# Reordering of work around the attention loop, the merge and the first expert block on the scalar, tensor and vector engines

A Trainium2 kernel in raw Bass, reviewed for correctness before it was run.

## The reference

~~~python
import jax, jax.numpy as jnp
from jax import lax
import numpy as np
D_MODEL = 1024
BATCH = 1
SEQ = 128
DEPTH = 1
DEC_BATCH = 1
DEC_SEQ = 256
PAST_LEN = 128
GRID_W = 64
N_HEADS_A = 8
HEAD_DIM_A = 64
D_ATT = N_HEADS_A * HEAD_DIM_A
KH_MAX = 8
KW = 16
Q_BLOCK = 128
D_RNN = 512
N_RG_BLOCKS = 8
RG_BLOCK = D_RNN // N_RG_BLOCKS
CONV_W = 4
CONV_PAD = (2, 1)
RG_C = 8.0
N_EXPERTS = 64
TOP_K = 8
N_GROUPS = 8
TOPK_GROUP = 4
D_EXPERT = 256
D_SHARED = 256
ROUTED_SCALE = 2.5
N_MOD = 6
EPS = 1e-6
NEG = -1e30
D_IN = 3 * D_ATT + 2 * D_RNN + 2 * D_MODEL
SPLITS = (D_ATT, 2 * D_ATT, 3 * D_ATT, 3 * D_ATT + D_RNN, 3 * D_ATT + 2 * D_RNN, 3 * D_ATT + 2 * D_RNN + D_MODEL)
kernel_name = "hybrid_natten_rglru_moe_diffusion_step"
def rmsnorm(x, g):
    xf = x.astype(jnp.float32)
    y = xf * lax.rsqrt(jnp.mean(xf * xf, axis=-1, keepdims=True) + EPS)
    return (y * g.astype(jnp.float32)).astype(x.dtype)
def adaln(cvec, w, b):
    m = jax.nn.silu(cvec) @ w + b
    return m.reshape(cvec.shape[0], N_MOD, D_MODEL)
def modulate(h, m, i):
    return h * (1.0 + m[:, i + 1][:, None, :]) + m[:, i][:, None, :]
def dwconv(x, w, b):
    y = lax.conv_general_dilated(x, w[:, None, :], window_strides=(1,), padding=[CONV_PAD],
                                 dimension_numbers=('NWC', 'WIO', 'NWC'), feature_group_count=D_RNN)
    return y + b
def _lin_combine(e1, e2):
    a1, b1 = e1
    a2, b2 = e2
    return a1 * a2, a2 * b1 + b2
def rglru(xc, wa, ba, wx, bx, lam, h0, reverse):
    B, T, _ = xc.shape
    xb = xc.reshape(B, T, N_RG_BLOCKS, RG_BLOCK)
    r = jax.nn.sigmoid((jnp.einsum('btnd,nde->btne', xb, wa).reshape(B, T, D_RNN) + ba).astype(jnp.float32))
    i = jax.nn.sigmoid((jnp.einsum('btnd,nde->btne', xb, wx).reshape(B, T, D_RNN) + bx).astype(jnp.float32))
    log_a = -RG_C * r * jax.nn.softplus(-lam.astype(jnp.float32))
    a = jnp.exp(log_a)
    u = jnp.sqrt(jnp.maximum(1.0 - jnp.exp(2.0 * log_a), 0.0)) * (i * xc.astype(jnp.float32))
    if reverse:
        a, u = jnp.flip(a, 1), jnp.flip(u, 1)
    a_cum, u_cum = lax.associative_scan(_lin_combine, (a, u), axis=1)
    h = a_cum * h0.astype(jnp.float32)[:, None, :] + u_cum
    h_last = h[:, -1]
    if reverse:
        h = jnp.flip(h, 1)
    return h.astype(xc.dtype), h_last.astype(xc.dtype)
def rg_branch(xr, yg, conv_w, conv_b, rg_wa, rg_ba, rg_wx, rg_bx, rg_lam, h0_f, h0_b):
    xc = dwconv(xr, conv_w, conv_b)
    hf, hf_last = rglru(xc, rg_wa[0], rg_ba[0], rg_wx[0], rg_bx[0], rg_lam[0], h0_f, False)
    hb, hb_last = rglru(xc, rg_wa[1], rg_ba[1], rg_wx[1], rg_bx[1], rg_lam[1], h0_b, True)
    return (hf + hb) * jax.nn.gelu(yg), hf_last, hb_last
def merge(o_a, o_b, ga, gb, w_pa, w_pb, w_out):
    return (jax.nn.sigmoid(ga) * (o_a @ w_pa) + jax.nn.sigmoid(gb) * (o_b @ w_pb)) @ w_out
def ctx_attention(q, k, v):
    B, S, H, dh = q.shape
    nb = S // Q_BLOCK
    qb = q.reshape(B, nb, Q_BLOCK, H, dh).transpose(1, 0, 2, 3, 4)
    scale = HEAD_DIM_A ** -0.5
    def block(qi):
        s = jnp.einsum('bqhd,bshd->bhqs', qi, k).astype(jnp.float32) * scale
        p = jax.nn.softmax(s, axis=-1).astype(v.dtype)
        return jnp.einsum('bhqs,bshd->bqhd', p, v)
    o = lax.map(block, qb)
    return o.transpose(1, 0, 2, 3, 4).reshape(B, S, H * dh)
def na_attention(q, k, v, k_ctx, v_ctx, rpb):
    B, T, H, dh = q.shape
    rows = T // GRID_W
    kh = min(KH_MAX, rows)
    qg = q.reshape(B, rows, GRID_W, H, dh)
    kg = k.reshape(B, rows, GRID_W, H, dh)
    vg = v.reshape(B, rows, GRID_W, H, dh)
    r = jnp.arange(rows)
    row_idx = jnp.clip(r - kh // 2, 0, rows - kh)[:, None] + jnp.arange(kh)[None, :]
    k_rows = kg[:, row_idx]
    v_rows = vg[:, row_idx]
    w = jnp.arange(GRID_W)
    col_start = jnp.clip(w - KW // 2, 0, GRID_W - KW)
    col_in = (w[None, :] >= col_start[:, None]) & (w[None, :] < col_start[:, None] + KW)
    drow = row_idx - r[:, None] + (KH_MAX - 1)
    dcol = jnp.clip(w[None, :] - w[:, None], -(KW - 1), KW - 1) + (KW - 1)
    bias = rpb[:, drow[:, None, :, None], dcol[None, :, None, :]]
    scale = HEAD_DIM_A ** -0.5
    s_loc = jnp.einsum('brwhd,brjkhd->bhrwjk', qg, k_rows).astype(jnp.float32) * scale + bias[None].astype(jnp.float32)
    s_loc = jnp.where(col_in[:, None, :], s_loc, NEG)
    s_ctx = jnp.einsum('brwhd,bshd->bhrws', qg, k_ctx).astype(jnp.float32) * scale
    n_loc = kh * GRID_W
    s = jnp.concatenate([s_loc.reshape(B, H, rows, GRID_W, n_loc), s_ctx], axis=-1)
    p = jax.nn.softmax(s, axis=-1).astype(v.dtype)
    p_loc = p[..., :n_loc].reshape(B, H, rows, GRID_W, kh, GRID_W)
    p_ctx = p[..., n_loc:]
    o = jnp.einsum('bhrwjk,brjkhd->brwhd', p_loc, v_rows) + jnp.einsum('bhrws,bshd->brwhd', p_ctx, v_ctx)
    return o.reshape(B, T, H * dh)
def mixer_context(h, w_in, conv_w, conv_b, rg_wa, rg_ba, rg_wx, rg_bx, rg_lam, w_pa, w_pb, w_out):
    B, S, _ = h.shape
    q, k, v, xr, yg, ga, gb = jnp.split(h @ w_in, SPLITS, axis=-1)
    q = q.reshape(B, S, N_HEADS_A, HEAD_DIM_A)
    k = k.reshape(B, S, N_HEADS_A, HEAD_DIM_A)
    v = v.reshape(B, S, N_HEADS_A, HEAD_DIM_A)
    o_a = ctx_attention(q, k, v)
    h0 = jnp.zeros((B, D_RNN), h.dtype)
    o_b, hf, hb = rg_branch(xr, yg, conv_w, conv_b, rg_wa, rg_ba, rg_wx, rg_bx, rg_lam, h0, h0)
    return merge(o_a, o_b, ga, gb, w_pa, w_pb, w_out), k, v, hf, hb
def mixer_latent(h, k_ctx, v_ctx, h0_f, h0_b, rpb, w_in, conv_w, conv_b, rg_wa, rg_ba, rg_wx, rg_bx, rg_lam, w_pa, w_pb, w_out):
    B, T, _ = h.shape
    q, k, v, xr, yg, ga, gb = jnp.split(h @ w_in, SPLITS, axis=-1)
    q = q.reshape(B, T, N_HEADS_A, HEAD_DIM_A)
    k = k.reshape(B, T, N_HEADS_A, HEAD_DIM_A)
    v = v.reshape(B, T, N_HEADS_A, HEAD_DIM_A)
    o_a = na_attention(q, k, v, k_ctx, v_ctx, rpb)
    o_b, _, _ = rg_branch(xr, yg, conv_w, conv_b, rg_wa, rg_ba, rg_wx, rg_bx, rg_lam, h0_f, h0_b)
    return merge(o_a, o_b, ga, gb, w_pa, w_pb, w_out)
def moe(h, w_router, b_router, w_gate_e, w_up_e, w_down_e, w_gate_s, w_up_s, w_down_s):
    B, T, D = h.shape
    t = h.reshape(B * T, D)
    n = t.shape[0]
    s = jax.nn.sigmoid((t @ w_router).astype(jnp.float32))
    sb = s + b_router.astype(jnp.float32)
    grp = sb.reshape(n, N_GROUPS, N_EXPERTS // N_GROUPS)
    gscore = lax.top_k(grp, 2)[0].sum(-1)
    _, gidx = lax.top_k(gscore, TOPK_GROUP)
    gmask = jax.nn.one_hot(gidx, N_GROUPS, dtype=jnp.float32).sum(1) > 0
    emask = jnp.repeat(gmask, N_EXPERTS // N_GROUPS, axis=1)
    _, idx = lax.top_k(jnp.where(emask, sb, NEG), TOP_K)
    wk = jnp.take_along_axis(s, idx, axis=-1)
    wk = wk / jnp.sum(wk, axis=-1, keepdims=True) * ROUTED_SCALE
    gates = jnp.einsum('nk,nke->ne', wk, jax.nn.one_hot(idx, N_EXPERTS, dtype=jnp.float32)).astype(t.dtype)
    act = jax.nn.silu(jnp.einsum('nd,edf->nef', t, w_gate_e)) * jnp.einsum('nd,edf->nef', t, w_up_e) * gates[:, :, None]
    routed = jnp.einsum('nef,efd->nd', act, w_down_e)
    shared = (jax.nn.silu(t @ w_gate_s) * (t @ w_up_s)) @ w_down_s
    return (routed + shared).reshape(B, T, D)
def setup_inputs(seed: int = 0) -> dict:
    key = jax.random.key(seed)
    ks = jax.random.split(key, 40)
    def nrm(k, shape, scale):
        return jax.random.normal(k, shape, jnp.float32) * scale
    u = jax.random.uniform(ks[20], (DEPTH, 2, D_RNN), jnp.float32, minval=0.9, maxval=0.999)
    a0 = u ** (1.0 / RG_C)
    rg_lam = jnp.log(a0) - jnp.log1p(-a0)
    return {
        "x_prompt": nrm(ks[0], (BATCH, SEQ, D_MODEL), 1.0),
        "x_sample": nrm(ks[1], (DEC_BATCH, DEC_SEQ, D_MODEL), 1.0),
        "cache_k": nrm(ks[2], (DEC_BATCH, DEPTH, PAST_LEN, N_HEADS_A, HEAD_DIM_A), 1.0),
        "cache_v": nrm(ks[3], (DEC_BATCH, DEPTH, PAST_LEN, N_HEADS_A, HEAD_DIM_A), 1.0),
        "state_h_fwd": nrm(ks[4], (DEC_BATCH, DEPTH, D_RNN), 0.5),
        "state_h_bwd": nrm(ks[5], (DEC_BATCH, DEPTH, D_RNN), 0.5),
        "c": nrm(ks[6], (DEC_BATCH, D_MODEL), 1.0),
        "c_ctx": nrm(ks[7], (D_MODEL,), 1.0),
        "norm1_g": 1.0 + nrm(ks[8], (DEPTH, D_MODEL), 0.05),
        "norm2_g": 1.0 + nrm(ks[9], (DEPTH, D_MODEL), 0.05),
        "final_g": 1.0 + nrm(ks[10], (D_MODEL,), 0.05),
        "w_ada": nrm(ks[11], (DEPTH, D_MODEL, N_MOD * D_MODEL), 0.5 * D_MODEL ** -0.5),
        "b_ada": nrm(ks[12], (DEPTH, N_MOD * D_MODEL), 0.02),
        "w_in": nrm(ks[13], (DEPTH, D_MODEL, D_IN), D_MODEL ** -0.5),
        "rpb": nrm(ks[14], (DEPTH, N_HEADS_A, 2 * KH_MAX - 1, 2 * KW - 1), 0.5),
        "conv_w": nrm(ks[15], (DEPTH, CONV_W, D_RNN), CONV_W ** -0.5),
        "conv_b": nrm(ks[16], (DEPTH, D_RNN), 0.02),
        "rg_wa": nrm(ks[17], (DEPTH, 2, N_RG_BLOCKS, RG_BLOCK, RG_BLOCK), RG_BLOCK ** -0.5),
        "rg_ba": nrm(ks[18], (DEPTH, 2, D_RNN), 0.02),
        "rg_wx": nrm(ks[19], (DEPTH, 2, N_RG_BLOCKS, RG_BLOCK, RG_BLOCK), RG_BLOCK ** -0.5),
        "rg_bx": nrm(ks[21], (DEPTH, 2, D_RNN), 0.02),
        "rg_lam": rg_lam,
        "w_pa": nrm(ks[22], (DEPTH, D_ATT, D_MODEL), D_ATT ** -0.5),
        "w_pb": nrm(ks[23], (DEPTH, D_RNN, D_MODEL), D_RNN ** -0.5),
        "w_out": nrm(ks[24], (DEPTH, D_MODEL, D_MODEL), D_MODEL ** -0.5),
        "w_router": nrm(ks[25], (DEPTH, D_MODEL, N_EXPERTS), D_MODEL ** -0.5),
        "b_router": nrm(ks[26], (DEPTH, N_EXPERTS), 0.01),
        "w_gate_e": nrm(ks[27], (DEPTH, N_EXPERTS, D_MODEL, D_EXPERT), D_MODEL ** -0.5),
        "w_up_e": nrm(ks[28], (DEPTH, N_EXPERTS, D_MODEL, D_EXPERT), D_MODEL ** -0.5),
        "w_down_e": nrm(ks[29], (DEPTH, N_EXPERTS, D_EXPERT, D_MODEL), D_EXPERT ** -0.5),
        "w_gate_s": nrm(ks[30], (DEPTH, D_MODEL, D_SHARED), D_MODEL ** -0.5),
        "w_up_s": nrm(ks[31], (DEPTH, D_MODEL, D_SHARED), D_MODEL ** -0.5),
        "w_down_s": nrm(ks[32], (DEPTH, D_SHARED, D_MODEL), D_SHARED ** -0.5),
    }
def reference(x_prompt, x_sample, cache_k, cache_v, state_h_fwd, state_h_bwd, c, c_ctx,
              norm1_g, norm2_g, final_g, w_ada, b_ada, w_in, rpb, conv_w, conv_b,
              rg_wa, rg_ba, rg_wx, rg_bx, rg_lam, w_pa, w_pb, w_out,
              w_router, b_router, w_gate_e, w_up_e, w_down_e, w_gate_s, w_up_s, w_down_s):
    x_ctx = x_prompt
    x_lat = x_sample
    new_k, new_v, new_hf, new_hb = [], [], [], []
    for l in range(DEPTH):
        mix_w = (w_in[l], conv_w[l], conv_b[l], rg_wa[l], rg_ba[l], rg_wx[l], rg_bx[l], rg_lam[l],
                 w_pa[l], w_pb[l], w_out[l])
        moe_w = (w_router[l], b_router[l], w_gate_e[l], w_up_e[l], w_down_e[l],
                 w_gate_s[l], w_up_s[l], w_down_s[l])
        m = adaln(c_ctx[None, :], w_ada[l], b_ada[l])
        h = modulate(rmsnorm(x_ctx, norm1_g[l]), m, 0)
        o, kc, vc, hf, hb = mixer_context(h, *mix_w)
        x_ctx = x_ctx + m[:, 2][:, None, :] * o
        h = modulate(rmsnorm(x_ctx, norm2_g[l]), m, 3)
        x_ctx = x_ctx + m[:, 5][:, None, :] * moe(h, *moe_w)
        new_k.append(kc)
        new_v.append(vc)
        new_hf.append(hf)
        new_hb.append(hb)
        m = adaln(c, w_ada[l], b_ada[l])
        h = modulate(rmsnorm(x_lat, norm1_g[l]), m, 0)
        o = mixer_latent(h, cache_k[:, l], cache_v[:, l], state_h_fwd[:, l], state_h_bwd[:, l], rpb[l], *mix_w)
        x_lat = x_lat + m[:, 2][:, None, :] * o
        h = modulate(rmsnorm(x_lat, norm2_g[l]), m, 3)
        x_lat = x_lat + m[:, 5][:, None, :] * moe(h, *moe_w)
    y_prompt = rmsnorm(x_ctx, final_g)
    y_sample = rmsnorm(x_lat, final_g)
    return (y_prompt, y_sample, jnp.stack(new_k, axis=1), jnp.stack(new_v, axis=1),
            jnp.stack(new_hf, axis=1), jnp.stack(new_hb, axis=1))
_drawn_inputs = setup_inputs
def setup_inputs(seed=0):
    import zlib
    import numpy as np
    out = dict(_drawn_inputs(seed))
    spreads = {}
    factors = {'rpb': 3.898, 'rg_ba': 7.392, 'rg_bx': 6.679, 'cache_k': 4.194, 'cache_v': 3.262}
    for name, (base, spread) in spreads.items():
        noise = np.random.default_rng([zlib.crc32(name.encode()), seed]).standard_normal(out[name].shape)
        drawn = base * np.exp(spread * noise) if base else spread * noise
        out[name] = __import__('jax').numpy.asarray(drawn.astype(out[name].dtype))
    for name, factor in factors.items():
        out[name] = (out[name] * factor).astype(out[name].dtype)
    return out
~~~

## The kernel before

This version passed the check below.

Parts that the change does not touch are left out, as marked.

~~~python
from contextlib import ExitStack
import concourse.bass as bass
from concourse import mybir
F32 = mybir.dt.float32
BF16 = mybir.dt.bfloat16
I32 = mybir.dt.int32
F32R = mybir.dt.float32r
ALU = mybir.AluOpType
ACT = mybir.ActivationFunctionType
AX = mybir.AxisListType.X
P = 128
D = 1024
KD = D // P
NCTX, NLAT = 128, 256
NTOK = NCTX + NLAT
TT = NTOK // P
H, DH = 8, 64
DATT = H * DH
GW = 64
KH, KW = 8, 16
DRNN = 512
CT = DRNN // P
NE, TOPK, NG = 64, 8, 8
GE = NE // NG
FE = 256
EPS = 1e-6
RG_C = 8.0
SCALED = 2.5
BIG = 1e30
CAP = P
HALF = P // 2
ORDER0, ORDER = "HHHHLLLLLL", "HLLHLHLLHL"
NGRP, EPG, BPG = 4, 16, 10
NPASS_BLK = NGRP * BPG
MAXPASS = 4
RING = 5
UN = BPG
NK = 3
NBLK = NPASS_BLK * MAXPASS
NSIDE = 2 * NPASS_BLK
FIXED = 4
PLACED = (0, 2, 4, 5, 7)
SCATTERED = BPG - len(PLACED)
FIRST_PLACED = (BPG - 3, BPG - 2)
ENDING = (0, 2, BPG - 3, BPG - 2, BPG - 1)
HEAVY = 16
EMPTY = 1024
MARK = 4096.0
TABLES = 3 + 7
RC = 387
LAT0 = 131
NTAB = NBLK + 4
NVEC = 52
LOWEST = -3.0e38
CH = 256
QW = 32
NQ = P // QW
MODS = (0, 1, 3, 4, 2, 5)
NADA = 4 * len(MODS)
NPAIR = H // 2
NSTEP = 3 * NPAIR
def hybrid_step(nc, x_prompt, x_sample, cache_k, cache_v, state_f, state_b, c, c_ctx,
# ... lines 63 to 67 left out
    with ctx:
        KB = 1024
        arena = ctx.enter_context(nc.sbuf_tensor("arena", [P, 207 * 256 + 160], F32))
# ... lines 71 to 73 left out
        def sem(name):
            return ctx.enter_context(nc.semaphore(name))
        bank = [ctx.enter_context(nc.psum_tensor(f"bank{i}", [P, 512], F32)) for i in range(8)]
# ... lines 77 to 126 left out
        EX = 44
        SLOTS, HIGHS = 4, 2
# ... lines 129 to 254 left out
        rpb_dram = nc.dram_tensor("rpb_dram", (7 * H, GW * P), F32, kind="Internal").ap()
        h2_dram = nc.dram_tensor("h2_dram", (NTOK, D), F32, kind="Internal").ap()
        y_dram = nc.dram_tensor("y_dram", (2 * NTOK, D), F32, kind="Internal").ap()
# ... lines 258 to 274 left out
        VALUE_BANK = (2, 3, 1)
        through = {j: n + 1 for n, (j, m) in enumerate(project_of)}
        NPROJ, FIRST_G = len(project_of), through[5]
# ... lines 278 to 285 left out
        S = {n: sem(n) for n in """added cond_loaded vec_loaded cache_loaded bias_loaded block_loaded
# ... lines 287 to 327 left out
        FIRST_SHARED = 5
        SHARED_BANK = (2, 3, 5)
        SPREAD_TURN = 4
# ... lines 331 to 335 left out
        FIRST_FOUR = heavy_places(ORDER0)
# ... lines 337 to 394 left out
        def low_step(i):
            last = 2 * KD * (i - 11)
            s = [s for s in range(NSTEP) if parts_through(s) >= last][0]
            return s if s >= NPAIR and last - parts_through(s - 1) <= 4 else s + 1
        def parts_through(s):
            return 8 * (s + 1) if s < NPAIR else 8 * NPAIR + 12 * (s + 1 - NPAIR)
        def half_rows(h):
# ... lines 402 to 405 left out
        def _(sp):
# ... lines 407 to 436 left out
            for t in range(TT):
                src = x_prompt[0] if t == 0 else x_sample[0, (t - 1) * P:t * P, :]
                sp.dma_start(x_sb[:, t, :], src).then_inc(rows_loaded[t], 16)
            for n in range(len(chunks)):
                load_weights(n)
# ... lines 442 to 463 left out
            def expert_at(n):
                return bass.ds(sp.value_load(seq_expert[0:1, n], min_val=0, max_val=NE - 1), 1)
            sp.wait_ge(S["o_evac"], NSTEP)
            for g, w in enumerate((w_gate_s, w_up_s)):
                sp.dma_start(shared_gu[:, 2048 * g:2048 * g + 2048], w[0].rearrange("(p k) n -> p (k n)", k=KD)).then_inc(S["shared_loaded"], 16)
            sp.wait_ge(S["out_mm"], 12)
            for n, x in enumerate(FIRST_FOUR):
# ... lines 471 to 474 left out
                load_dn(x, None, slice(n, n + 1))
            sp.wait_ge(S["passes_ready"], 1)
            passes = sp.value_load(more_i[0:1, 0:1], min_val=0, max_val=MAXPASS - 1) + 1
            late = []
            for u in range(BPG):
# ... lines 480 to 486 left out
                late = now
            sp.wait_ge(S["passes_ready"], 2)
            with sp.Fori(1, passes * NGRP) as b:
                late = [(x, expert_at(bass.ds(b * EPG + (x - EPG), 1))) for x in turns[False][-1]]
                for u in range(BPG):
# ... lines 492 to 496 left out
                    late = now
            sp.wait_ge(S["added"], scatters_ahead(passes * NGRP - 1, UN - 1, True))
            sp.sem_inc(S["sp_turn"], 1)
            sp.wait_ge(S["dn_used"], (passes * NGRP - 1) * EPG + (turns[False][UN - 3][-1] + 1))
            sp.sem_inc(S["sp_turn"], 1)
            for t in range(TT):
# ... lines 503 to 511 left out
        def _(pool):
# ... lines 513 to 522 left out
            pool.memset(minus_half[:, :], -0.5).then_inc(S["consts"], 1)
            pool.memset(quarter[:, :], 0.25).then_inc(S["consts"], 1)
            pool.memset(one[:, :], 1.0).then_inc(S["consts"], 1)
            pool.memset(block_w[:, :, :, :, :], 0.0).then_inc(S["zero_filled"], 1)
# ... lines 527 to 691 left out
            gather(1, 1)
            pool.wait_ge(S["passes_ready"], 1)
            passes = pool.value_load(more_i[0:1, 0:1], min_val=0, max_val=MAXPASS - 1) + 1
            block_turn(0, True)
# ... lines 696 to 700 left out
        def _(act):
# ... lines 702 to 735 left out
            act.wait_ge(S["soft_step"], 1)
            act.activation(abs_lam[:, :], abs_lam[:, :], ACT.Exp, scale=-1.0).then_inc(S["soft_step"], 1)
            act.wait_ge(S["soft_step"], 2)
            act.wait_ge(S["consts"], 3)
            act.activation(softplus[:, :], abs_lam[:, :], ACT.Ln, bias=one[:, 0:1]).then_inc(S["soft_step"], 1)
            def evacuate(n):
                act.wait_ge(S["w_mm"], n + 1)
                src = bank[2 + n % 2]
                j, m = project_of[n]
                if j == 4:
                    act.sem_inc(S["w_evac"], 1)
                    return
                if j < 2:
                    ins = act.activation(q_t[:, 2 * j + m, :], src[:, 0:NTOK], ACT.Copy, scale=DH ** -0.5)
                elif j < 4:
                    ins = act.activation(k_t[:, 2 * (j - 2) + m, :], src[:, 0:NTOK], ACT.Copy)
                elif j < 6:
                    ins = act.activation(v_sb[:, m, :], bank[VALUE_BANK[m]][:, :], ACT.Copy)
                elif j < 8:
                    t = 2 * (j - 6) + m
                    if t == 0:
                        act.wait_ge(S["zero_filled"], 6)
                    act.activation(xr_pad[:, t, 2:2 + NCTX], src[:, 0:NCTX], ACT.Copy)
                    ins = act.activation(xr_pad[:, t, LAT0 + 2:LAT0 + 2 + NLAT], src[:, NCTX:NTOK], ACT.Copy)
                elif j < 10:
                    ins = act.activation(yg[:, 2 * (j - 8) + m, :], src[:, 0:NTOK], ACT.Copy)
                elif j < 14:
                    ins = act.activation(ga[:, 2 * (j - 10) + m, :], src[:, 0:NTOK], ACT.Tanh, scale=0.5)
                else:
                    ins = act.activation(gb[:, 2 * (j - 14) + m, :], src[:, 0:NTOK], ACT.Tanh, scale=0.5)
                ins.then_inc(S["w_evac"], 1)
            def split_after(i):
                split_high(act, number[("in", in_order[i + 2])])
            def grow(n, dst, by):
                for t in range(CT * (n % 2), CT * (n % 2) + CT):
                    act.activation(dst[:, t // CT, t % CT, :], gate_r[:, t // CT, t % CT, :], ACT.Exp, scale=by[:, t:t + 1],
                                   bias=by[:, t:t + 1]).then_inc(S["e2_done" if dst is gate_e else "a_done"], 1)
            def spread_copy(i, dst, scale):
# ... lines 774 to 806 left out
            act.activation(gate_e[:, :, :, :], gate_e[:, :, :, :], ACT.Sqrt, scale=-0.25,
                           bias=quarter[:, 0:1]).then_inc(S["root_done"], 1)
            act.wait_ge(S["rpb_stored"], 16)
            evacuate(12)
            act.wait_ge(S["w_evac"], 12)
            act.activation(yg[:, :, :], yg[:, :, :], ACT.Gelu_apprx_tanh).then_inc(S["gelu_done"], 1)
            evacuate(13)
            split_after(6)
            evacuate(14)
            evacuate(15)
            split_after(7)
            act.wait_ge(S["ckt_mm"], 1)
            act.activation(ck_t[:, :, :].rearrange("p m s -> p (m s)"), bank[0][:, :], ACT.Copy).then_inc(S["ckt_evac"], 1)
            act.wait_ge(S["kn_mm"], 1)
            act.activation(k_new[:, :], bank[1][:, :], ACT.Copy).then_inc(S["kn_evac"], 1)
            evacuate(16)
            split_after(8)
            for n in range(17, 20):
                evacuate(n)
            split_after(9)
            spread_copy(0, gate_mix, 0.5)
            act.wait_ge(S["kn_evac"], 1)
            act.wait_ge(S["w_evac"], FIRST_G)
            act.dma_start(new_k[0, 0].rearrange("s h d -> s (h d)"), k_new[:, :]).then_inc(S["kv_stored"], 16)
            act.dma_start(new_v[0, 0].rearrange("s h d -> s (h d)"), v_sb[:, 0, :]).then_inc(S["kv_stored"], 16)
            act.wait_ge(S["ob_ready"], 1)
            for r in range(2):
                src = bass.AP(rpb_dram.tensor, (1 - r) * H * GW * P + P // 2 - 1, [[P - 1, GW], [GW * P, 6 * H], [1, GW]])
                act.dma_start(bias_sb[GW * r:GW * r + GW, :, :, :].rearrange("p s h c -> p (s h) c"), src).then_inc(S["bias_loaded"], 16)
            evacuated = FIRST_G
            for s in range(NSTEP + 1):
                if s < NSTEP:
                    q, t = unit(s)
                    for e in range(2):
                        act.wait_ge(S["max_ready"], 2 * s + e + 1)
                        if s:
                            act.wait_ge(S["pt_mm"], 2 * s - 1 + e)
                        if t == 0:
                            ins = act.activation(e_sb[:, e, 0:NCTX], bank[e][:, 0:NCTX], ACT.Exp,
                                                 bias=neg_max[:, e:e + 1], accum_out=row_sum[:, e:e + 1])
                        else:
                            ins = act.activation(e_sb[:, e, :], s_sb[:, e, :], ACT.Exp,
                                                 bias=neg_max[:, e:e + 1], accum_out=row_sum[:, e:e + 1])
                        ins.then_inc(S["exp_done"], 1)
                if s:
                    q, t = unit(s - 1)
                    act.wait_ge(S["o_mm"], s)
                    act.activation(oa_t[:, q, t * P:(t + 1) * P], bank[6 + (s - 1) % 2][:, 0:P], ACT.Copy).then_inc(S["o_evac"], 1)
                    if t == 2:
                        act.wait_ge(S["o_evac"], s)
                        act.activation(oa_hi[:, q, :], oa_t[:, q, :], ACT.Copy).then_inc(S["oa_high"], 1)
                while s < NSTEP and evacuated < FIRST_G + parts_through(s) // KD:
                    i = in_order.index(project_of[evacuated][0])
                    if project_of[evacuated][1] == 1:
                        if i + 2 < len(in_order):
                            split_after(i)
                        else:
                            split_high(act, number[(("pa", "pb")[i + 2 - len(in_order)], 0)])
                    evacuate(evacuated)
                    evacuated += 1
                if s == 1:
                    act.activation(ob_hi[:, :, :], ob_t[:, :, :], ACT.Copy).then_inc(S["ob_high"], 1)
            split_high(act, number[("pa", 1)])
            for m in range(KD):
                if m == 4:
                    split_high(act, number[("out", 0)])
                act.wait_ge(S["merge_done"], m + 1)
                act.activation(merged_hi[:, m, :], merged[:, m, :], ACT.Copy).then_inc(S["merged_high"], 1)
                if m == 3:
                    split_high(act, number[("pb", 1)])
            split_high(act, number[("out", 1)])
            act.wait_ge(S["hl_mm"], 1)
            act.activation(h_last_rows[:, :], bank[6][0:8, 0:P], ACT.Copy).then_inc(S["hl_copied"], 1)
            act.wait_ge(S["hl_copied"], 1)
            act.dma_start(new_hf[0].rearrange("a (t p) -> (a t) p", p=P), h_last_rows[0:4, :]).then_inc(S["hl_stored"], 16)
            act.dma_start(new_hb[0].rearrange("a (t p) -> (a t) p", p=P), h_last_rows[4:8, :]).then_inc(S["hl_stored"], 16)
            act.wait_ge(S["merge_done"], KD)
            act.dma_start(final_g_sb[:, :], final_g.rearrange("(a n) -> a n", a=1).to_broadcast([P, D])).then_inc(S["late_loaded"], 16)
            act.dma_start(router_b[:, :], b_router[0:1, :].to_broadcast([P, NE])).then_inc(S["late_loaded"], 16)
            act.dma_start(w_router_sb[:, :, :], w_router[0].rearrange("(p k) n -> p k n", k=KD)).then_inc(S["router_loaded"], 16)
            for n in range(number[("out", 2)], number[("out", 3)] + 1):
                split_high(act, n)
            act.activation(fold_junk[:, :], quarter[:, 0:1], ACT.Sigmoid)
            act.wait_ge(S["late_row"], 1)
            for t in range(TT):
# ... lines 892 to 931 left out
            shared_silu(1)
            act.wait_ge(S["passes_ready"], 1)
            passes = act.value_load(more_i[0:1, 0:1], min_val=0, max_val=MAXPASS - 1) + 1
            act.wait_ge(S["h2_stored"], 16 * TT)
            def x_copy(i):
# ... lines 937 to 974 left out
            block_turn(0, True)
            with act.Fori(1, passes * NGRP - 1) as b:
                block_turn(b, False)
            block_turn(passes * NGRP - 1, False, True)
            act.wait_ge(S["dn_half"], passes * NPASS_BLK)
            act.activation(y_hi[1][:, 0:512], bank[3][:, :], ACT.Copy, scale=slot_gate[:, UN - 1:UN]).then_inc(S["y_half"], 1)
            act.wait_ge(S["dn_used"], passes * NE)
            act.activation(y_hi[1][:, 512:1024], bank[7][:, :], ACT.Copy, scale=slot_gate[:, UN - 1:UN]).then_inc(S["y_ready"], 1)
            for t in range(TT):
# ... lines 984 to 988 left out
        def _(pe):
# ... lines 990 to 1049 left out
            pe.wait_ge(S["vec_loaded"], 7 * 16)
            pe.transpose(bank[7][:, 0:NVEC], vec_rows[:, :], ident[0:NVEC, 0:NVEC]).then_inc(S["vec_mm"], 1)
            def project(n, ks=range(KD)):
                j, m = project_of[n]
# ... lines 1054 to 1117 left out
            for m in range(4):
                mm = pe.transpose(bank[0][:, m * P:(m + 1) * P], ck_raw[:, m * P:(m + 1) * P], ident[:, :])
            mm.then_inc(S["ckt_mm"], 1)
            pe.wait_ge(S["w_evac"], 16)
            for m in range(4):
                mm = pe.transpose(bank[1][:, m * P:(m + 1) * P], k_t[:, m, 0:NCTX], ident[:, :])
            mm.then_inc(S["kn_mm"], 1)
            project(16)
# ... lines 1126 to 1149 left out
            def turn(s):
                for e in range(2):
# ... lines 1152 to 1154 left out
                    for j in range(1 if s < NPAIR else 3):
                        mm = pe.transpose(bank[4 + e][:, j * P:(j + 1) * P], e_sb[:, e, j * P:(j + 1) * P], ident[:, :])
                    mm.then_inc(S["pt_mm"], 1)
            def values(s):
# ... lines 1159 to 1167 left out
                                       start=(j == 0), stop=(j == len(vs) - 1))
                mm.then_inc(S["o_mm"], 1)
            def project_parts(lo, hi):
                for n in range(lo // KD, (hi + KD - 1) // KD):
                    project(FIRST_G + n, range(max(lo - n * KD, 0), min(hi - n * KD, KD)))
            pe.wait_ge(S["ckt_evac"], 1)
            pe.wait_ge(S["w_evac"], FIRST_G)
            for s in range(NSTEP):
                lo, hi = parts_through(s - 1) if s else 0, parts_through(s)
                held = 4 if s == NSTEP - 1 else 0
                scores(s)
                if s:
                    project_parts(lo, lo + 3)
                    values(s - 1)
                    lo += 3
                project_parts(lo, hi - held)
                turn(s)
                if held:
                    project_parts(hi - held, hi)
            values(NSTEP - 1)
            for i in range(2):
                for b, (kind, o) in enumerate((("pa", (oa_hi, oa_lo)), ("pb", (ob_hi, ob_lo)))):
                    w = arrived(kind, i)
                    if i == 0 and b == 1:
                        pe.wait_ge(S["ob_split"], 1)
                    for m in range(4):
                        if i:
                            pe.wait_ge(S["merge_gated"], 4 * b + m + 1)
                        for k in range(4):
                            if i == 0 and b == 0 and m == 0:
                                pe.wait_ge(S["oa_ready"], k + 1)
                            at_m = k * 512 + m * P
                            mm = three_products(bank[4 * b + m][:, 0:NTOK], [a[:, at_m:at_m + P] for a in w],
                                                [a[:, k, :] for a in o], k == 0, k == 3)
                        mm.then_inc(S["merge_mm"], 1)
            pe.wait_ge(S["hl_ready"], 1)
            pe.wait_ge(S["merge_gated"], 2 * KD)
            pe.transpose(bank[6][0:8, 0:P], h_last[:, :], ident[:, :]).then_inc(S["hl_mm"], 1)
            for c in range(4):
                w = arrived("out", c)
                for t in range(TT):
                    if c == 2 and t:
                        pe.wait_ge(S["out_done"], t)
                    out = bank[t] if c < 2 else bank[(3, 0, 1)[t]]
                    for j in range(4):
                        kk = 4 * (c % 2) + j
                        if c < 2 and t == 0:
                            pe.wait_ge(S["merged_ready"], kk + 1)
                        mm = three_products(out[:, :], [a[:, kk, t * P:(t + 1) * P] for a in (merged_hi, merged_lo)],
                                            [a[:, j * 512:(j + 1) * 512] for a in w], kk == 0, kk == KD - 1)
                    mm.then_inc(S["out_mm"], 1)
            def turn_rows2(t):
                pe.wait_ge(S["xhat2"], t + 1)
                for half in range(2):
                    n = 2 * t + half
                    if n >= 4:
                        pe.wait_ge(S["h2_act" if half else "h2_ready"], 1)
                    if n == 2:
                        pe.wait_ge(S["hl_copied"], 1)
                    for j in range(4):
                        k = 4 * half + j
                        mm = pe.transpose(bank[4 + n % 4][:, j * P:(j + 1) * P], xhat2[:, t, k:D:KD], ident[:, :])
                    mm.then_inc(S["xt2"], 1)
            def route(t):
# ... lines 1232 to 1243 left out
            for n in range(6):
# ... lines 1245 to 1247 left out
                for j in range(4):
                    mm = pe.transpose(bank[6 + n % 2][:, j * P:(j + 1) * P], h2_t[:, 4 * half + j, t * P:(t + 1) * P], ident[:, :])
                mm.then_inc(S["h2r_mm"], 1)
            def shared_gate_up(t, ks):
                wide = shared_gu[:, :].rearrange("p (g k n) -> p g k n", g=2, n=FE)
                for k in ks:
# ... lines 1254 to 1257 left out
            def shared_turn_act(t):
# ... lines 1259 to 1261 left out
                for k in range(2):
                    mm = pe.transpose(bank[4][:, k * P:(k + 1) * P], act_sb[:, k:FE:2], ident[:, :])
                mm.then_inc(S["sh_at_mm"], 1)
            def shared_down(t, outs):
# ... lines 1266 to 1279 left out
            pe.wait_ge(S["shared_loaded"], 32)
            shared_gate_up(0, range(0, 5))
            pe.wait_ge(S["chosen_ready"], 1)
            pe.wait_ge(S["tables_made"], 3)
# ... lines 1284 to 1292 left out
            mm.then_inc(S["rank_mm"], 1)
            shared_gate_up(0, range(5, KD))
            pe.wait_ge(S["picks_made"], 1)
            pe.wait_ge(S["sides_evac"], 1)
            side_values(bank[1], rank_et).then_inc(S["sorted_mm"], 1)
            shared_gate_up(1, range(0, 2))
            pe.wait_ge(S["h2r_evac"], 6)
            for n in range(2):
# ... lines 1301 to 1303 left out
                early_rows(n, slice(0, 2)).then_inc(S["idx_mm"], 1)
                shared_gate_up(1, range(2 + 2 * n, 4 + 2 * n))
            pe.wait_ge(S["gates_made"], 1)
            for t in range(TT):
                mm = pe.transpose(bank[6][0:NE, t * P:(t + 1) * P], gates[:, t, :], ident[:, :])
            mm.then_inc(S["sides_mm"], 1)
            shared_gate_up(1, range(6, KD))
            pe.wait_ge(S["picks_made"], 3)
            pe.wait_ge(S["sides_evac"], 2)
            side_values(bank[0], gate_et)
            pe.matmul(bank[0][0:1, 384:384 + NE], expert_no[:, :], seq_pick[:, :], start=True, stop=True)
            pe.matmul(bank[0][:, 256:256 + NSIDE], load_et[:, :], side_pick[:, :], start=True, stop=True).then_inc(S["sorted_mm"], 1)
            shared_turn_act(0)
            shared_gate_up(2, range(0, 5))
            pe.wait_ge(S["tables_ready"], 1)
            pe.wait_ge(S["idx_ready"], 4)
            for n in range(2):
                if n:
                    pe.wait_ge(S["num_step"], 4)
                early_rows(n, slice(2, 8)).then_inc(S["early_mm"], 1)
            def block_rows(i, u):
                pe.wait_ge(S["onehot_ready"], i + 1)
                for t in range(TT):
                    mm = pe.matmul(bank[7][:, 0:8], onehot[u % 2][:, t, :], row_tab[:, bass.ds(i, 1), t, :]
                                   .rearrange("p a c -> p (a c)"), start=(t == 0), stop=(t == TT - 1))
                mm.then_inc(S["idx_mm"], 1)
            pe.wait_ge(S["passes_ready"], 1)
            passes = pe.value_load(more_i[0:1, 0:1], min_val=0, max_val=MAXPASS - 1) + 1
            def turn_tokens(i, u, first):
                pe.wait_ge(gathered[u % 2], 16 * (u // 2 + 1) if first else (i - u % 2) * 8 + 16)
                for k in range(KD):
                    mm = pe.transpose(bank[k // 4][:, (k % 4) * P:(k % 4 + 1) * P], xg[u % 2][:, k * P:(k + 1) * P], ident[:, :])
                mm.then_inc(S["xgt_mm"], 1)
            def gate_up(u, b, first):
                experts = turns[first][u]
                for x in experts:
                    pe.wait_ge(gu_ready[slot_of(x, first)], turn_of(x, None if first else b) * 32)
                for k in range(KD):
                    for x in experts:
                        at_x = rows_of(x, experts)
                        cols = slice(k * CAP + at_x.start, k * CAP + at_x.stop)
                        wide = gu[slot_of(x, first)][:, :].rearrange("p (g k n) -> p g k n", g=2, n=FE)
                        mm = pe.matmul(bank[2 + u % 2][at_x, :].rearrange("p (g n) -> p g n", g=2), x_t[:, cols], wide[:, :, k, :],
                                       start=(k == 0), stop=(k == KD - 1))
                        if k == KD - 1:
                            mm.then_inc(S["gu_used"], 1)
# ... lines 1350 to 1430 left out
            def block_turn(b, first, last=False):
                for u in range(UN):
# ... lines 1433 to 1462 left out
                    for k in range(2):
                        mm = pe.transpose(bank[4][:, k * P:(k + 1) * P], act_sb[:, k:FE:2], ident[:, :])
                    mm.then_inc(S["at_mm"], 1)
                    if not last or u + 3 < UN:
                        pe.wait_ge(S["idx_ready"], 2 * i + 6)
                        block_rows(i + 3, u + 3)
                    if first and u == SPREAD_TURN:
                        pe.wait_ge(S["late_row"], 1)
                        pe.wait_ge(S["x_first"], i + 2)
                        pe.wait_ge(S["x_second"], i + 2)
                        pe.wait_ge(S["a_ready"], i + 1)
                        for n in range(4):
                            spread(n, spread_bank(n), m_late)
                    for t in shared_turn(u, first):
                        pe.wait_ge(S["shared_loaded"], 48)
                        shared_down(t, shared_outs(u))
                    if u and is_placed(u - 1, first, last) and not (last and u == UN - 1):
                        place(u - 1, b, last, first)
                if last:
                    place_ending(b)
            shared_gate_up(2, range(5, 6))
            turn_tokens(0, 0, True)
            shared_gate_up(2, range(6, KD))
            shared_turn_act(1)
            pe.wait_ge(S["num_step"], 6)
            block_rows(2, 2)
            block_turn(0, True)
            with pe.Fori(1, passes * NGRP - 1) as b:
                block_turn(b, False)
            block_turn(passes * NGRP - 1, False, True)
        @block.vector
        def _(dve):
            go = link(dve, S["dve_step"])
            CW, CB, BA, BX, LAM, H0 = 0, 16, 20, 28, 36, 44
            def normalise(n, t, dst, signal):
                dve.tensor_scalar(dst[:, t, :], x_sb[:, t, :], rstd[:, n, t:t + 1], None, ALU.mult).then_inc(signal, 1)
            for t in range(TT):
                dve.wait_ge(S["rstd_made"], t + 1)
                normalise(0, t, xhat, S["xhat1"])
            def row(a, h):
                dve.wait_ge(S["ada_mm"], 4 * a + 2 * h + 2)
                dve.tensor_copy(m_row[a % 2][:, 512 * h:512 * h + 512], bank[6 + h][:, :]).then_inc(S["ada_row"], 1)
# ... lines 1505 to 1567 left out
            dve.wait_ge(S["e2_done"], 8)
            dve.tensor_scalar(gate_e[:, :, :, :], gate_e[:, :, :, :], 1.0, None, ALU.min).then_inc(S["e2_capped"], 1)
            row(3, 0)
            low(6)
# ... lines 1572 to 1576 left out
            def scan(d):
                dve.wait_ge(S["a_done"], 8)
                for t in range(CT):
                    for lo, hi, init in ((0, NCTX, 0.0), (LAT0, RC, vec_t[:, H0 + CT * d + t:H0 + CT * d + t + 1])):
                        cut = slice(lo, hi) if d == 0 else slice(hi - 1, lo - 1 if lo else None, -1)
                        go(dve.tensor_tensor_scan(gate_i[:, d, t, cut], gate_r[:, d, t, cut], gate_e[:, d, t, cut],
                                                  init, ALU.mult, ALU.add))
# ... lines 1584 to 1589 left out
            low(9)
            go(dve.tensor_copy(h_last[:, 0:CT], gate_i[:, 0, :, NCTX - 1]))
            dve.tensor_copy(h_last[:, CT:2 * CT], gate_i[:, 1, :, 0]).then_inc(S["hl_ready"], 1)
            dve.wait_ge(S["gelu_done"], 1)
            for lo, hi, at_tok in ((0, NCTX, 0), (LAT0, RC, NCTX)):
                dst = ob_t[:, :, at_tok:at_tok + hi - lo]
                go(dve.tensor_tensor(dst, gate_i[:, 0, :, lo:hi], gate_i[:, 1, :, lo:hi], ALU.add))
                go(dve.tensor_tensor(dst, dst, yg[:, :, at_tok:at_tok + hi - lo], ALU.mult))
            dve.engine_nop().then_inc(S["ob_ready"], 1)
            row(5, 0)
            low(10)
# ... lines 1601 to 1603 left out
            for s in range(NSTEP + 1):
                if s:
                    n = NCTX if s - 1 < NPAIR else 384
                    for e in range(2):
# ... lines 1608 to 1610 left out
                        dve.tensor_copy(pt_sb[:, e, 0:n], bank[4 + e][:, 0:n]).then_inc(S["pt_evac"], 1)
                if s < NSTEP:
                    q, t = unit(s)
                    if s == NPAIR:
                        dve.wait_ge(S["bias_loaded"], 32)
                        dve.wait_ge(S["mask_made"], 2)
                        go(dve.tensor_tensor(bias_sb[:, :, :, :].rearrange("p s h c -> p (s h) c"),
                                             bias_sb[:, :, :, :].rearrange("p s h c -> p (s h) c"),
                                             col_mask[:, :].unsqueeze(1).to_broadcast([P, 6 * H, GW]), ALU.add))
                    for e in range(2):
                        dve.wait_ge(S["s_mm"], 2 * s + e + 1)
                        if t == 0:
                            dve.tensor_reduce(neg_max[:, e:e + 1], bank[e][:, 0:NCTX], AX, ALU.max, negate=True).then_inc(S["max_ready"], 1)
                        else:
                            first = 2 if t == 1 else 0
                            dve.tensor_tensor(s_sb[:, e, 0:NLAT].rearrange("p (j c) -> p j c", c=GW),
                                              bank[e][:, 0:NLAT].rearrange("p (j c) -> p j c", c=GW),
                                              bias_sb[:, first:first + 4, 2 * q + e, :], ALU.add)
                            go(dve.tensor_copy(s_sb[:, e, NLAT:384], bank[e][:, NLAT:384]))
                            dve.tensor_reduce(neg_max[:, e:e + 1], s_sb[:, e, :], AX, ALU.max, negate=True).then_inc(S["max_ready"], 1)
                    n = NCTX if t == 0 else 384
                    for e in range(2):
                        dve.wait_ge(S["exp_done"], 2 * s + e + 1)
                        go(dve.reciprocal(row_inv[:, e:e + 1], row_sum[:, e:e + 1]))
                        dve.tensor_scalar(e_sb[:, e, 0:n], e_sb[:, e, 0:n], row_inv[:, e:e + 1], None, ALU.mult).then_inc(S["p_ready"], 1)
                if s == 2:
                    dve.wait_ge(S["ob_high"], 1)
                    dve.tensor_tensor(ob_lo[:, :, :], ob_t[:, :, :], ob_hi[:, :, :].bitcast(F32), ALU.subtract).then_inc(S["ob_split"], 1)
                if s and unit(s - 1)[1] == 2:
                    q = unit(s - 1)[0]
                    dve.wait_ge(S["oa_high"], q + 1)
                    dve.tensor_tensor(oa_lo[:, q, :], oa_t[:, q, :], oa_hi[:, q, :].bitcast(F32), ALU.subtract).then_inc(S["oa_ready"], 1)
                while split_next < len(in_order) + 2 and low_step(split_next) == s:
                    if split_next < len(in_order):
                        low(split_next)
                    else:
                        split_low(dve, number[(("pa", "pb")[split_next - len(in_order)], 0)])
                    split_next += 1
            def merged_low(m):
                dve.wait_ge(S["merged_high"], m + 1)
                dve.tensor_tensor(merged_lo[:, m, :], merged[:, m, :], merged_hi[:, m, :].bitcast(F32),
                                  ALU.subtract).then_inc(S["merged_ready"], 1)
            for i in range(2):
                for m in range(4):
                    dve.wait_ge(S["merge_mm"], 8 * i + m + 1)
                    g = ga[:, 4 * i + m, :]
                    dve.scalar_tensor_tensor(g, g, 1.0, bank[m][:, 0:NTOK], ALU.add, ALU.mult).then_inc(S["merge_gated"], 1)
                split_low(dve, number[("out", 0)] if i else number[("pa", 1)])
                for m in range(4):
                    dve.wait_ge(S["merge_mm"], 8 * i + m + 5)
                    g = gb[:, 4 * i + m, :]
                    dve.scalar_tensor_tensor(g, g, 1.0, bank[4 + m][:, 0:NTOK], ALU.add, ALU.mult).then_inc(S["merge_gated"], 1)
                    dve.wait_ge(S["merge_gated"], 8 * i + m + 5)
                    at_m = 4 * i + m
                    dve.tensor_tensor(merged[:, at_m, :], ga[:, at_m, :], gb[:, at_m, :], ALU.add).then_inc(S["merge_done"], 1)
# ... lines 1666 to 1750 left out
            def select(i, u, first=False):
                kind = (ORDER if u >= UN or not first else ORDER0)[u % UN] == "H"
                dve.tensor_tensor(onehot[u % 2][:, :, :].rearrange("p t (h c) -> p t h c", h=2),
                                  rank_of[:, 2 * int(kind) + u % 2, :].rearrange("p (h c) -> p h c", h=2).unsqueeze(1).to_broadcast([P, TT, 2, HALF]),
                                  rank_tab[:, bass.ds(i, 1), :].rearrange("p a (t h) -> p (a t) h", h=2).unsqueeze(3)
                                  .to_broadcast([P, TT, 2, HALF]), ALU.is_equal).then_inc(S["onehot_ready"], 1)
            def slot_numbers(u):
# ... lines 1758 to 1804 left out
            go(dve.tensor_copy(seq_expert[:, 0:NE], bank[0][0:1, 384:384 + NE]))
            dve.engine_nop().then_inc(S["passes_ready"], 1)
            shared_a(0)
            shared_act(1)
# ... lines 1809 to 1821 left out
            def later_experts():
# ... lines 1823 to 1825 left out
                for kind in "HL":
                    for u, v in zip(kinds(ORDER0, kind), kinds(ORDER, kind)):
                        x, y, n = turns[True][u][0], turns[False][v][0], len(turns[True][u])
                        go(dve.tensor_copy(more[:, :, y:y + n], again(seq_expert[:, x:x + n], n)))
                dve.engine_nop().then_inc(S["passes_ready"], 1)
            def later_tables(tab):
                go(dve.tensor_copy(tab(1)[:, BPG:NPASS_BLK], tab(0)[:, BPG:NPASS_BLK]))
# ... lines 1833 to 1985 left out
_INS = ['x_prompt', 'x_sample', 'cache_k', 'cache_v', 'state_h_fwd', 'state_h_bwd', 'c', 'c_ctx', 'norm1_g', 'norm2_g',
        'final_g', 'w_ada', 'b_ada', 'w_in', 'rpb', 'conv_w', 'conv_b', 'rg_wa', 'rg_ba', 'rg_wx', 'rg_bx', 'rg_lam',
        'w_pa', 'w_pb', 'w_out', 'w_router', 'b_router', 'w_gate_e', 'w_up_e', 'w_down_e', 'w_gate_s', 'w_up_s', 'w_down_s']
_OUTS = [(1, 128, 1024), (1, 256, 1024), (1, 1, 128, 8, 64), (1, 1, 128, 8, 64), (1, 1, 512), (1, 1, 512)]
def kernel(**inputs):
# ... lines 1991 to 1996 left out
    for name in _INS:
        a = _np.ascontiguousarray(inputs[name])
        arrays[f"in_{name}_dram"] = a
        args.append(nc.dram_tensor(f"in_{name}_dram", a.shape, _mybir.dt.from_np(a.dtype), kind="ExternalInput").ap())
    for i, shape in enumerate(_OUTS):
        args.append(nc.dram_tensor(f"out_{i}_dram", shape, _mybir.dt.float32, kind="ExternalOutput").ap())
# ... lines 2003 to 2006 left out
~~~

## The change

The change removes stalls at the seams between phases. The scalar engine warms the Exp table early, issues the bias loads one attention step later, and makes the high half of the recurrent output a step later, with the vector engine's matching subtraction moved as well. The tensor engine keeps the last two parts of the final gate projection until after the last `values`, so that it has work while the last attention output is evacuated and split. It also moves the `h_last` transpose inside the output projection, and places the `passes` register load behind the first token transposes.

~~~diff
--- before.py
+++ after.py
@@ -824,16 +824,18 @@
             for n in range(17, 20):
                 evacuate(n)
             split_after(9)
             spread_copy(0, gate_mix, 0.5)
+            act.activation(fold_junk[:, :], quarter[:, 0:1], ACT.Exp)
             act.wait_ge(S["kn_evac"], 1)
             act.wait_ge(S["w_evac"], FIRST_G)
             act.dma_start(new_k[0, 0].rearrange("s h d -> s (h d)"), k_new[:, :]).then_inc(S["kv_stored"], 16)
             act.dma_start(new_v[0, 0].rearrange("s h d -> s (h d)"), v_sb[:, 0, :]).then_inc(S["kv_stored"], 16)
-            act.wait_ge(S["ob_ready"], 1)
-            for r in range(2):
-                src = bass.AP(rpb_dram.tensor, (1 - r) * H * GW * P + P // 2 - 1, [[P - 1, GW], [GW * P, 6 * H], [1, GW]])
-                act.dma_start(bias_sb[GW * r:GW * r + GW, :, :, :].rearrange("p s h c -> p (s h) c"), src).then_inc(S["bias_loaded"], 16)
+            def load_bias():
+                act.wait_ge(S["ob_ready"], 1)
+                for r in range(2):
+                    src = bass.AP(rpb_dram.tensor, (1 - r) * H * GW * P + P // 2 - 1, [[P - 1, GW], [GW * P, 6 * H], [1, GW]])
+                    act.dma_start(bias_sb[GW * r:GW * r + GW, :, :, :].rearrange("p s h c -> p (s h) c"), src).then_inc(S["bias_loaded"], 16)
             evacuated = FIRST_G
             for s in range(NSTEP + 1):
                 if s < NSTEP:
                     q, t = unit(s)
@@ -854,18 +856,20 @@
                     act.activation(oa_t[:, q, t * P:(t + 1) * P], bank[6 + (s - 1) % 2][:, 0:P], ACT.Copy).then_inc(S["o_evac"], 1)
                     if t == 2:
                         act.wait_ge(S["o_evac"], s)
                         act.activation(oa_hi[:, q, :], oa_t[:, q, :], ACT.Copy).then_inc(S["oa_high"], 1)
-                while s < NSTEP and evacuated < FIRST_G + parts_through(s) // KD:
+                if s == 1:
+                    load_bias()
+                while evacuated < FIRST_G + parts_through(min(s, NSTEP - 1)) // KD - (s == NSTEP - 1):
                     i = in_order.index(project_of[evacuated][0])
                     if project_of[evacuated][1] == 1:
                         if i + 2 < len(in_order):
                             split_after(i)
                         else:
                             split_high(act, number[(("pa", "pb")[i + 2 - len(in_order)], 0)])
                     evacuate(evacuated)
                     evacuated += 1
-                if s == 1:
+                if s == 2:
                     act.activation(ob_hi[:, :, :], ob_t[:, :, :], ACT.Copy).then_inc(S["ob_high"], 1)
             split_high(act, number[("pa", 1)])
             for m in range(KD):
                 if m == 4:
@@ -1182,10 +1186,11 @@
                     lo += 3
                 project_parts(lo, hi - held)
                 turn(s)
                 if held:
-                    project_parts(hi - held, hi)
+                    project_parts(hi - held, hi - 2)
             values(NSTEP - 1)
+            project_parts(hi - 2, hi)
             for i in range(2):
                 for b, (kind, o) in enumerate((("pa", (oa_hi, oa_lo)), ("pb", (ob_hi, ob_lo)))):
                     w = arrived(kind, i)
                     if i == 0 and b == 1:
@@ -1199,14 +1204,15 @@
                             at_m = k * 512 + m * P
                             mm = three_products(bank[4 * b + m][:, 0:NTOK], [a[:, at_m:at_m + P] for a in w],
                                                 [a[:, k, :] for a in o], k == 0, k == 3)
                         mm.then_inc(S["merge_mm"], 1)
-            pe.wait_ge(S["hl_ready"], 1)
-            pe.wait_ge(S["merge_gated"], 2 * KD)
-            pe.transpose(bank[6][0:8, 0:P], h_last[:, :], ident[:, :]).then_inc(S["hl_mm"], 1)
             for c in range(4):
                 w = arrived("out", c)
                 for t in range(TT):
+                    if c == 0 and t == 1:
+                        pe.wait_ge(S["hl_ready"], 1)
+                        pe.wait_ge(S["merge_gated"], 2 * KD)
+                        pe.transpose(bank[6][0:8, 0:P], h_last[:, :], ident[:, :]).then_inc(S["hl_mm"], 1)
                     if c == 2 and t:
                         pe.wait_ge(S["out_done"], t)
                     out = bank[t] if c < 2 else bank[(3, 0, 1)[t]]
                     for j in range(4):
@@ -1318,18 +1324,17 @@
             pe.wait_ge(S["tables_ready"], 1)
             pe.wait_ge(S["idx_ready"], 4)
             for n in range(2):
                 if n:
+                    shared_gate_up(2, range(5, 6))
                     pe.wait_ge(S["num_step"], 4)
                 early_rows(n, slice(2, 8)).then_inc(S["early_mm"], 1)
             def block_rows(i, u):
                 pe.wait_ge(S["onehot_ready"], i + 1)
                 for t in range(TT):
                     mm = pe.matmul(bank[7][:, 0:8], onehot[u % 2][:, t, :], row_tab[:, bass.ds(i, 1), t, :]
                                    .rearrange("p a c -> p (a c)"), start=(t == 0), stop=(t == TT - 1))
                 mm.then_inc(S["idx_mm"], 1)
-            pe.wait_ge(S["passes_ready"], 1)
-            passes = pe.value_load(more_i[0:1, 0:1], min_val=0, max_val=MAXPASS - 1) + 1
             def turn_tokens(i, u, first):
                 pe.wait_ge(gathered[u % 2], 16 * (u // 2 + 1) if first else (i - u % 2) * 8 + 16)
                 for k in range(KD):
                     mm = pe.transpose(bank[k // 4][:, (k % 4) * P:(k % 4 + 1) * P], xg[u % 2][:, k * P:(k + 1) * P], ident[:, :])
@@ -1479,11 +1484,12 @@
                     if u and is_placed(u - 1, first, last) and not (last and u == UN - 1):
                         place(u - 1, b, last, first)
                 if last:
                     place_ending(b)
-            shared_gate_up(2, range(5, 6))
             turn_tokens(0, 0, True)
             shared_gate_up(2, range(6, KD))
+            pe.wait_ge(S["passes_ready"], 1)
+            passes = pe.value_load(more_i[0:1, 0:1], min_val=0, max_val=MAXPASS - 1) + 1
             shared_turn_act(1)
             pe.wait_ge(S["num_step"], 6)
             block_rows(2, 2)
             block_turn(0, True)
@@ -1632,9 +1638,9 @@
                     for e in range(2):
                         dve.wait_ge(S["exp_done"], 2 * s + e + 1)
                         go(dve.reciprocal(row_inv[:, e:e + 1], row_sum[:, e:e + 1]))
                         dve.tensor_scalar(e_sb[:, e, 0:n], e_sb[:, e, 0:n], row_inv[:, e:e + 1], None, ALU.mult).then_inc(S["p_ready"], 1)
-                if s == 2:
+                if s == 3:
                     dve.wait_ge(S["ob_high"], 1)
                     dve.tensor_tensor(ob_lo[:, :, :], ob_t[:, :, :], ob_hi[:, :, :].bitcast(F32), ALU.subtract).then_inc(S["ob_split"], 1)
                 if s and unit(s - 1)[1] == 2:
                     q = unit(s - 1)[0]
~~~

## The check

The check is the build for the chip, then a run in the instruction-level simulator with its race detector on. The run must end, and the outputs must be finite and agree with the reference within bounds. The ways it can end:

A. it passes
B. a data race: two accesses to the same memory (SBUF, PSUM or DRAM) that nothing orders, a PSUM bank conflict among them
C. a semaphore race: a wait that different increments can meet, or an increment or clear that is not ordered with a wait and can change what the wait sees
D. deadlock or hang: instructions wait on each other for ever, whether the build finds the cycle, the simulator stops, or the run times out
E. NaN or inf turns up in an output or on the way
F. wrong values: finite, but they differ from the reference by more than the check allows
G. a read of memory that was never written or still holds another tile's data, or an access out of bounds
H. the build refuses the kernel: no space, an operand or instruction that the hardware rules do not allow, or a check of the builder such as low-precision accumulation
I. the chip stops the program with an error

## The review, before the run

**Counts.** `parts_through(11)` is 32 + 12·8 = 128, so 16 projections follow `FIRST_G`. Scalar evacuates 0 to 19 before the loop, so `FIRST_G` is 20 and the last projection is n = 35.

- The calls (124,126) and (126,128) give ks 4,5 and 6,7 of n = 35, so every part is still issued once.
- The new `while` limit is 35 at s = 11 and 36 at s = 12. n = 34 is therefore evacuated at s = 11 and n = 35 at s = 12, and none is lost.

**Last gate projection against the merge (least trusted).** n = 35 accumulates in `bank[2 + n % 2]`, which is bank 3. `evacuate(35)` reads `src[:, 0:NTOK]` there. The first `pa` merge writes `bank[4 * b + m][:, 0:NTOK]`, which is bank 3 at m = 3.

The visible waits before that write are those in `arrived("pa", 0)` and `pe.wait_ge(S["oa_ready"], k + 1)` up to 4.

- `oa_ready` 4 comes from vector's `oa_lo` of q = 3, which waits for `oa_high` 4. Scalar signals that at s = 12.
- Before the change, `evacuate(35)` ran at s = 11, ahead of that signal, so the chain covered bank 3 with no explicit wait.
- Now scalar at s = 12 does `oa_t`, then `oa_hi` with `oa_high` 4, then `split_high` of ("pb", 0), then `evacuate(35)`. The read follows the signal that releases the tensor engine.
- The `pa` 0 splits cannot help. The high half is made at n = 33. `low_step(18)` is 11, so the low half precedes s = 12.
- No `w_evac` wait was added to the merge.

By rough timing, m = 0 to 2 may take longer than one weight split plus one evacuation, so the values could come out right. Nothing orders the two accesses, though, and they cover the same columns of bank 3. The Trainium skill's PSUM page says a tensor write and a scalar read of one bank and quadrant must be kept apart by semaphore.

Bank 2 is safe, because n = 34 is evacuated before `oa_high` 4. `gb[:, 7]` is safe for vector, because its reader follows `pa` 1, which scalar splits after `evacuate(35)`.

**A second weakened chain.** `sp.wait_ge(S["o_evac"], NSTEP)` releases the load into `shared_gu`. It used to imply that all projections were finished. Now ks 6,7 of n = 35 follow `values(11)`, so it does not. If `shared_gu` overlays the projection's operands, that is another race. The layout is not shown.

**Deadlock at the tail.** `values(11)` needs vector's `pt_evac` at the start of s = 12. Scalar's s = 12 needs `o_mm` 12 and then `w_mm` 36. The tensor engine issues those in that order, so there is no cycle.

**Bias load.** Scalar waits for `ob_ready` at s = 1, and vector signals it before its loop. `rpb_stored` was awaited earlier. Vector first uses `bias_sb` at s = 4 after `bias_loaded` 32. Scalar's s = 0 writes follow `max_ready`, which is later than `ob_ready` on vector. Safe.

**`ob_high`.** It is produced at scalar s = 2. Vector waits for it at s = 3 after `exp_done` of step 3, which scalar issues after its own s = 2. Safe.

**`h_last` transpose.** `bank[6]` is still guarded by `merge_gated` 16. The out matmuls into bank 0 at c = 0 now start without that wait. However, `arrived("out", 0)` needs vector's low split, which comes after its i = 1 reads of banks 0 to 3. Scalar waits for `hl_mm` only after splitting `out` 1. Safe.

**`passes` moved.** `turn_tokens(0, 0, True)` writes banks 0 and 1 and no longer follows `passes_ready`. Vector reads `bank[0][0:1, 384:384 + NE]` just before that signal. It is safe only if `num_step` 4 is reached after that copy, which the hidden lines would have to show. `turn_tokens` does not use `passes`.

**Moved k = 5 of `shared_gate_up(2)`.** Bank 5 was already open across `early_rows`, and the k order is unchanged. Safe.

**Exp warm-up.** `quarter` is ready through `consts` 3. Only `fold_junk`'s place in the arena is unknown.

Chances: A 9%, B 83%, C 1%, D 3%, E 0.5%, F 2%, G 1%, H 0.3%, I 0.2%.

Forecast: B.

## The result

The version failed with a data race.

~~~text
PsumBankConflict: PSUM bank conflict (core 0): PE WRITE(bank3) and the earlier Activation READ(bank3) both use PSUM bank 3, partitions 0-31, and nothing orders them: the earlier instruction is Activation instruction #167 and engine PE is only synchronized with Activation instructions through #165. Two engines may not access one 2048-byte PSUM bank within the same 32-partition quadrant at the same time, reads included and whether or not their bytes overlap (here partitions 0-127 on Activation and 0-127 on PE): the bank is one single-ported RAM per partition and the hardware does not arbitrate. On trn2 the NEFF runs to completion and NRT reports TRAINIUM_NC_ERROR_TYPE_PSUM_COLLISION (NRT_EXEC_COMPLETED_WITH_ERR, code 1004), a colliding read can return corrupted data and a colliding Activation or DVE write is mostly dropped; measured for every pairing of a PE write, an Activation read or write and a DVE read or write in one block, clean across quadrants and across banks. Order the two with a semaphore wait, or put them on different banks. (neuron-cc's scheduler fences such pairs, in a pass concourse does not run; Tile serializes the accesses to each PSUM bank.)
Prior Instruction I-2236 : ACT Activation wait:S[w_mm]>=36 out=[dt.float32@gb_128_set+2688:[[3072, 128], [1, 384]]] in=[dt.float32@bank3_set:[[512, 128], [1, 384]], 0, 0.5, 0] func=ActivationFunctionType.Tanh  update:S[w_evac]++1
Current Instruction I-4330 :  PE Matmult out=[dt.float32@bank3_set:[[512, 128], [1, 384]]] in=[dt.float32r@oa_hi_134_set:[[1536, 128], [1, 384]], dt.float32r@chunk_lo0_95_set+384:[[2048, 128], [1, 128]]] start_tensor_calc=True stop_tensor_calc=False tile_size=(128, 128) tile_position=(0, 0) 
~~~

## The repair

A later version passed the same check. Against the failing version:

~~~diff
--- before.py
+++ after.py
@@ -1192,18 +1192,20 @@
             project_parts(hi - 2, hi)
             for i in range(2):
                 for b, (kind, o) in enumerate((("pa", (oa_hi, oa_lo)), ("pb", (ob_hi, ob_lo)))):
                     w = arrived(kind, i)
                     if i == 0 and b == 1:
                         pe.wait_ge(S["ob_split"], 1)
                     for m in range(4):
                         if i:
                             pe.wait_ge(S["merge_gated"], 4 * b + m + 1)
+                        elif b == 0 and m == 3:
+                            pe.wait_ge(S["w_evac"], NPROJ)
                         for k in range(4):
                             if i == 0 and b == 0 and m == 0:
                                 pe.wait_ge(S["oa_ready"], k + 1)
                             at_m = k * 512 + m * P
                             mm = three_products(bank[4 * b + m][:, 0:NTOK], [a[:, at_m:at_m + P] for a in w],
                                                 [a[:, k, :] for a in o], k == 0, k == 3)
                         mm.then_inc(S["merge_mm"], 1)
             for c in range(4):
                 w = arrived("out", c)
~~~

## Why

**The two instructions.** The tool's earlier instruction is the scalar engine's Tanh with `wait:S[w_mm]>=36`, which reads `bank3_set` and writes `gb_128_set+2688`.

- `evacuate(n)` waits for `n + 1`, so this is `evacuate(35)`.
- The offset 2688 is 7 · 384, which is `gb[:, 7, :]`, the last gate slice.
- `src = bank[2 + n % 2]` gives bank 3 for n = 35.

The current instruction is a tensor engine matmul into bank 3, from `oa_hi` at offset 0 and `chunk_lo0_95_set+384`, with `start_tensor_calc=True`. Since `at_m = k * 512 + m * P`, offset 384 is k = 0 and m = 3. It belongs to the first `pa` merge (i = 0, b = 0), which writes `bank[4 * b + m][:, 0:NTOK]`. Both accesses cover columns 0 to 383 on all 128 partitions.

**Why the order held before.** No wait named it. `parts_through(11)` is 128, so the old limit at s = 11 was 20 + 16 = 36 and `evacuate(35)` ran in that trip. The merge waits for `oa_ready` up to 4. The vector engine signals the fourth after `oa_high` 4, which the scalar engine gives at s = 12, after `evacuate(35)` in its own order. The chain therefore covered bank 3.

**What broke it.** The new limit subtracts `(s == NSTEP - 1)`, so s = 11 stops at 35 and `evacuate(35)` moves to s = 12. There the code order is the `oa_t` copy, the `oa_hi` copy with `oa_high` 4, a `split_high`, then `evacuate(35)`. The signal that releases the merge now comes before the read.

The tool says the tensor engine is synchronized through #165 while the read is #167. That fits #165 as the `oa_hi` copy and #166 as the split, although the body of `split_high` is left out.

On the tensor side, `project_parts(hi - 2, hi)` after `values(NSTEP - 1)` completes n = 35 just before the merge. That gives `w_mm` 36 before the read. It does not place the read before the next write. Bank 2 stays covered, because `evacuate(34)` still runs at s = 11.

**The repair.** The lines `elif b == 0 and m == 3:` and `pe.wait_ge(S["w_evac"], NPROJ)` stand ahead of the first product into bank 3. Every `evacuate` adds exactly one to `w_evac`, and 36 projections make `NPROJ` 36. The value is therefore reached only when the Tanh that reads bank 3 has completed and made its own increment.

This cures the fault, because it adds the missing order on the hardware as well as for the checker. It creates no cycle: the scalar engine's last evacuation needs `w_mm` 36, and the tensor engine issues those matmuls earlier in its code.

The repair consists of those two lines only. The Exp warm-up, the later `load_bias()`, the shifted `ob_high` and `ob_split`, the moved `h_last` transpose and the moved `passes` load are all unchanged in the version that passed. They had no part in this failure and break nothing that this check sees.

**Not settled.** Restoring the old evacuation limit while keeping the new tensor order should also restore the chain, at the price of the scalar engine waiting at s = 11 (not run; some waits in `values` and `project` are left out). The message reports missing order. It does not show that the two accesses overlapped in time.

## On a chip

It could do harm: the Trainium skill's PSUM page says a tensor engine write and a scalar engine read of one bank and quadrant at the same time raise a collision error, and the colliding read can return wrong data, here the last gate slice. The tool message says the same (code 1004). Whether the two would overlap in this kernel is not shown, since the products for m = 0 to 2 run first and may leave the read time to finish.

## The review in hindsight

The review forecast B and named the exact pair: `evacuate(35)` reading bank 3 and the first `pa` merge at m = 3.

The deciding step was "Now scalar at s = 12 does `oa_t`, then `oa_hi` with `oa_high` 4, then `split_high` of ("pb", 0), then `evacuate(35)`. The read follows the signal that releases the tensor engine." It came from working out the new limit as 35 at s = 11 and 36 at s = 12, and then asking which wait of the merge still came after the read. It also rejected the weight splits as cover, and treated favourable timing as no substitute for an order. Its remark that no `w_evac` wait was added is the line the repair supplies.

Its open doubts over `shared_gu`, the moved `passes` load and the place of `fold_junk` were marked as resting on hidden lines. The repaired version leaves all three as they were and passes, so none was a fault under this check.

## What to carry to other kernels

When an instruction is moved later on one engine, list every signal that engine gives between the old place and the new one. A wait that one of those signals meets no longer covers the moved access by itself, even if no line about that buffer was edited. For each PSUM bank that is reused, find the wait that orders the last read before the next write. If it is only implied by another semaphore's place in program order, wait on the reader's own completion count.
